# A change to a kernel

A Trainium2 kernel in raw Bass for eight cores. Each change is traced through the code before it is run; then its result is given, and at the end why.

## The inputs

From the reference program:

~~~python
D_MODEL = 1024
BATCH = 8
SEQ = 4096
DEPTH = 1
CHUNK = 64
N_LEFT_CHUNKS = 8
BAND = (N_LEFT_CHUNKS + 1) * CHUNK
D_MIX = D_MODEL
D_ATTN = D_MIX // 2
HEAD_DIM = 64
N_HEADS = D_ATTN // HEAD_DIM
D_POOL = D_MIX - D_ATTN
POOL_WINDOWS = (2, 4, 8, 16)
N_POOL_GROUPS = len(POOL_WINDOWS)
POOL_GROUP_DIM = D_POOL // N_POOL_GROUPS
REL_CLIP = 128
N_REL = 2 * REL_CLIP + 1
D_FF = 2816
D_IN = 3 * D_ATTN + D_POOL
EPS = 1e-6
NEG_INF = -1e30
def setup_inputs(seed: int = 0) -> dict:
    key = jax.random.key(seed)
    ks = jax.random.split(key, 20)
    f32 = jnp.float32
    L = DEPTH
    def nrm(k, shape, fan_in):
        return jax.random.normal(k, shape, f32) * fan_in ** -0.5
    def gain(k, shape):
        return 1.0 + 0.1 * jax.random.normal(k, shape, f32)
    return {
        "x": jax.random.normal(ks[0], (BATCH, SEQ, D_MODEL), f32),
        "ffn1_norm": gain(ks[1], (L, D_MODEL)),
        "ffn1_w_gate": nrm(ks[2], (L, D_MODEL, D_FF), D_MODEL),
        "ffn1_w_up": nrm(ks[3], (L, D_MODEL, D_FF), D_MODEL),
        "ffn1_w_down": nrm(ks[4], (L, D_FF, D_MODEL), D_FF),
        "mix_norm": gain(ks[5], (L, D_MODEL)),
        "w_in": nrm(ks[6], (L, D_MODEL, D_IN), D_MODEL),
        "q_norm": gain(ks[7], (L, HEAD_DIM)),
        "k_norm": gain(ks[8], (L, HEAD_DIM)),
        "rel_bias": 0.5 * jax.random.normal(ks[9], (L, N_HEADS, N_REL), f32),
        "pool_w": nrm(ks[10], (L, N_POOL_GROUPS, POOL_GROUP_DIM, POOL_GROUP_DIM), POOL_GROUP_DIM),
        "pool_scale": gain(ks[11], (L, D_POOL)),
        "w_out": nrm(ks[12], (L, D_MIX, D_MODEL), D_MIX),
        "ffn2_norm": gain(ks[13], (L, D_MODEL)),
        "ffn2_w_gate": nrm(ks[14], (L, D_MODEL, D_FF), D_MODEL),
        "ffn2_w_up": nrm(ks[15], (L, D_MODEL, D_FF), D_MODEL),
        "ffn2_w_down": nrm(ks[16], (L, D_FF, D_MODEL), D_FF),
        "final_norm": gain(ks[17], (L, D_MODEL)),
    }
~~~

## The kernel

This version passes the check below. Parts that the changes do not touch are left out, as marked.

~~~python
import numpy as np
from contextlib import ExitStack
import concourse.bass as bass
import concourse.mybir as mybir
from concourse.bass_utils import run_bass_kernel_spmd
F32 = mybir.dt.float32
BF16 = mybir.dt.bfloat16
ALU = mybir.AluOpType
AF = mybir.ActivationFunctionType
AX = mybir.AxisListType
D = 1024
DFF = 2816
NFC = DFF // 128
NDC = D // 128
T = 512
NR = 5
EPS = 1e-6
POOL_W = (2, 4, 8, 16)
G1, GM, G2, GF, QG, KG, PSC = 0, 8, 16, 24, 32, 33, 34
GCOL = {"N1": G1, "NM": GM, "N2": G2, "NF": GF}
MASKED = -30000.0
N_REL = 257
UNIT = {"g1": (0, 11), "d1": (11, 8), "in": (19, 4), "out": (23, 2), "g2": (25, 11), "d2": (36, 8)}
COLS = {"g1": 4096, "d1": 2816, "in": 4096, "out": 4096, "g2": 4096, "d2": 2816}
HELD = 6
def stages(NT):
    out = [dict(kind="NX", norm=("N1", 0))]
    out.append(dict(kind="GU", f=1, t=0, fin=[], sq=[(("N1", 1), 10)]))
    out.append(dict(kind="D", f=1, t=0, norm=("N1", 1)))
    out.append(dict(kind="GU", f=1, t=1, fin=[(("NM", 0), 2)], sq=[]))
    out.append(dict(kind="P", t=0, norm=None))
    out.append(dict(kind="DA", f=1, t=1, a=0, norm=None, hold=True))
    out.append(dict(kind="W", t=0))
    out.append(dict(kind="DT", f=1, t=1, norm=("N2", 0)))
# ... lines 35 to 39 left out
        out.append(dict(kind="GU", f=2, t=i - 1, fin=fin, sq=sq))
        out.append(dict(kind="P", t=i, norm=("N1", i + 1) if more else None))
        out.append(dict(kind="DA", f=2, t=i - 1, a=i, norm=("N1", i + 1) if more else None, hold=not more))
# ... lines 43 to 51 left out
    out.append(dict(kind="NX", norm=("NF", NT - 1)))
    return out
def build_program(S):
    NT = S // T
# ... lines 56 to 58 left out
    w_h = {
        "g1": dt("wgu1", [11, 128, 4096], F32, kind="ExternalInput").ap(),
        "d1": dt("wd1", [8, 128, 2816], F32, kind="ExternalInput").ap(),
        "in": dt("win", [4, 128, 4096], F32, kind="ExternalInput").ap(),
        "out": dt("wout", [2, 128, 4096], F32, kind="ExternalInput").ap(),
        "g2": dt("wgu2", [11, 128, 4096], F32, kind="ExternalInput").ap(),
# ... lines 65 to 69 left out
    invc_h = dt("invc", [128, 64], F32, kind="ExternalInput").ap()
    bias_h = dt("biasT", [128, 8 * 320], F32, kind="ExternalInput").ap()
    rows_h = dt("rows", [128, 136 + 8 * N_REL], F32, kind="ExternalInput").ap()
    y_h = dt("y", [NT, 128, NDC * T], F32, kind="ExternalOutput").ap()
    sc_h = dt("scratch", [44, 128, 4096], BF16, kind="Internal").ap()
# ... lines 75 to 77 left out
    units, first_unit = [], {}
    n_gu = n_d = 0
    for s_, st_ in enumerate(plan):
# ... lines 81 to 112 left out
    uses, cast, copied, copy_of = {}, [], [], {}
    copies_in_slot = [0] * NR
    copy_count = {}
    for n, u in enumerate(units):
        k = uses.get(u, 0)
        uses[u] = k + 1
        at = {"g1": 1 + u[1] % 3, "d1": 1 + u[1] % 3, "g2": u[1] % 3, "d2": u[1] % 3}.get(u[0], u[1] % 2)
        cast.append(k <= at)
        copied.append(k == at)
        if k == at:
            copies_in_slot[n % NR] += 1
            copy_of[u] = (n % NR, 16 * copies_in_slot[n % NR])
        copy_count[n] = copies_in_slot[n % NR]
    landed = {n: 16 * sum(cast[m] == cast[n] for m in range(n % NR, n + 1, NR)) for n in range(len(units))}
    def a_units(i):
        return 16 if i == 0 else 20
    def a_base(i):
        return 0 if i == 0 else 16 + 20 * (i - 1)
    def a_unit(i, n):
        per = a_units(i) // 4
        return n // per, (4, 0, 1, 2, 3)[n % per]
    def pair_end(i, n):
        return n % (a_units(i) // 4) == a_units(i) // 4 - 1
    def d_groups(i):
        if i == 0:
            return [13 if n % 4 == 0 else 6 for n in range(16)] + [8]
        if i == NT - 1:
            return [11 if n % 5 == 0 else 5 for n in range(20)] + [8]
        return [12] + [12 if n % 5 == 0 else 7 for n in range(1, 20)] + [16]
    def chunks_done(i, n):
        g = d_groups(i)
        return range(sum(g[:n]) // NFC, sum(g[:n + 1]) // NFC)
    with ExitStack() as es:
        E = es.enter_context
        sb = lambda name, shape, dtype: E(nc.sbuf_tensor(name, shape, dtype))
# ... lines 148 to 152 left out
        V = sb("V", [128, 8, 4, 3, 64], BF16)
        qz = sb("qz", [128, 4, 2, T], BF16)
        tab = sb("tab", [128, 8, 320], F32)
        PT = sb("PT", [128, 4, 2, T], BF16)
        ub = sb("ub", [128, 2, 16 + T], F32)
        tails = sb("tails", [128, 4, 16], F32)
# ... lines 159 to 168 left out
        epsc = sb("epsc", [128, 2], F32)
# ... lines 170 to 172 left out
        invc = sb("invc_s", [128, 4, 16], F32)
        gd = sb("gd", [128, 8], F32)
        ps = E(nc.psum_tensor("ps", [128, 4096], F32))
        rows = xt[:, 2].rearrange("p c t -> p (c t)")[:, 0:136 + 8 * N_REL]
        sem = lambda name: E(nc.semaphore(name))
        s_prm, s_c, s_c16 = sem("prm"), sem("const"), sem("const16")
        s_w = [sem(f"w{s}") for s in range(NR)]
        s_wc = [sem(f"wc{s}") for s in range(NR)]
        s_cp = [sem(f"cp{s}") for s in range(NR)]
        s_x0 = [sem(f"x0_{c}") for c in range(4)]
        s_x = [sem(f"x{b}") for b in range(3)]
        s_y = [sem(f"y{b}") for b in range(3)]
        p_gate, p_up, p_down = sem("p_gate"), sem("p_up"), sem("p_down")
        p_u, p_qk, p_ones, p_v, p_pool = sem("p_u"), sem("p_qk"), sem("p_ones"), sem("p_v"), sem("p_pool")
        p_s, p_pv, p_out, p_sum = sem("p_s"), sem("p_pv"), sem("p_out"), sem("p_sum")
        a_silu, a_u, a_sq, a_ln, a_rr = sem("a_silu"), sem("a_u"), sem("a_sq"), sem("a_ln"), sem("a_rr")
        a_v, a_pool, a_exp, a_dln, a_den = sem("a_v"), sem("a_pool"), sem("a_exp"), sem("a_dln"), sem("a_den")
        a_nsq, a_nln, a_rstd = sem("a_nsq"), sem("a_nln"), sem("a_rstd")
        v_set, v_guard = sem("v_set"), sem("v_guard")
        v_hid, v_res, v_mres = sem("v_hid"), sem("v_res"), sem("v_mres")
        v_add, v_h = sem("v_add"), sem("v_h")
        v_tree, v_dT, v_qk, v_bias, v_o = sem("v_tree"), sem("v_dT"), sem("v_qk"), sem("v_bias"), sem("v_o")
        block = E(nc.Block())
        bank = lambda b: ps[:, b * 512:(b + 1) * 512]
        SETUP = 7
        TREE = (2, 3, 4, 5)
        def wslot(n, cols):
            return wr[:, n % NR, 0:cols]
        def w_sem(n):
            return (s_wc if cast[n] else s_w)[n % NR]
        def freed(n):
            s_ = max(s for s in first_unit if first_unit[s] <= n and plan[s]["kind"] not in ("NX",))
            st_, k = plan[s_], n - first_unit[s_]
            if st_["kind"] == "GU":
                return p_up, 22 * gu_no[s_] + 2 * k + 2
            if st_["kind"] in ("D", "DA"):
                return p_down, 8 * d_no[s_] + k + 1
            if st_["kind"] == "DT":
                return p_down, 8 * d_no[s_] + HELD + k + 1
            if st_["kind"] == "P":
                return ((p_u, 4 * st_["t"] + 4), (p_qk, 8 * st_["t"] + 4), (p_qk, 8 * st_["t"] + 8),
                        (p_v, 4 * st_["t"] + 4))[k]
            return p_out, 8 * st_["t"] + 4 * k + 4
        def h_done(nm):
            kind, k = h_reader[nm]
            return (p_up, 22 * k + 22) if kind == "GU" else (p_v, 4 * k + 4)
        def tensor_program(e):
            def token_sums(nm):
                q = norm_no[nm]
                e.wait_ge(v_add, 7 * q + 7)
                if q >= 1:
                    e.wait_ge(a_nln, q)
                e.matmul(bank(7), lhsT=onesf[:], rhs=nacc[:, q % 2, :], start=True, stop=True).then_inc(p_sum, 1)
            def gate_up(s_, st_):
                g, n0 = gu_no[s_], first_unit[s_]
                nm = ("N1" if st_["f"] == 1 else "N2", st_["t"])
                h, q = hT[:, h_slot[nm]], norm_no[nm]
                before = plan[s_ - 1]["kind"]
                if before not in ("NX", "DT"):
                    e.wait_ge(v_h, 8 * q + 8)
                prev_d = [d for s, d in d_no.items() if s < s_]
                prev_a = [p["a"] for p in plan[:s_] if p["kind"] == "DA"]
                j0 = 0
                if before == "NX":
                    w = wslot(n0, 4096).rearrange("p (m c f) -> p m c f", m=2, c=NDC)
                    e.wait_ge(w_sem(n0), landed[n0])
                    for c in range(NDC):
                        e.wait_ge(v_h, 8 * q + c + 1)
                        for j in range(2):
                            ins = e.matmul(bank(j), lhsT=w[:, 0, c, j * 128:j * 128 + 128], rhs=h[:, c, :], start=(c == 0),
                                           stop=(c == NDC - 1))
                            if c == NDC - 1:
                                ins.then_inc(p_gate, 1)
                            ins = e.matmul(bank(2 + j), lhsT=w[:, 1, c, j * 128:j * 128 + 128], rhs=h[:, c, :],
                                           start=(c == 0), stop=(c == NDC - 1))
                            if c == NDC - 1:
                                ins.then_inc(p_up, 1)
                    j0 = 2
                for j in range(j0, NFC):
                    n = n0 + j // 2
                    w = wslot(n, 4096).rearrange("p (m c f) -> p m c f", m=2, c=NDC)
                    lo = (j % 2) * 128
                    if j >= 2:
                        e.wait_ge(a_silu, 22 * g + j - 1)
                    elif prev_d:
                        e.wait_ge(v_res, 8 * max(prev_d) + 7 + j)
                    if j % 2 == 0:
                        e.wait_ge(w_sem(n), landed[n])
                    for c in range(NDC):
                        if j == 0 and before == "DT":
                            e.wait_ge(v_h, 8 * q + c + 1)
                        ins = e.matmul(bank(j % 2), lhsT=w[:, 0, c, lo:lo + 128], rhs=h[:, c, :], start=(c == 0),
                                       stop=(c == NDC - 1))
                    ins.then_inc(p_gate, 1)
                    if j >= 2:
                        e.wait_ge(v_hid, 22 * g + j - 1)
                    elif prev_a:
                        e.wait_ge(v_o, 8 * max(prev_a) + 7 + j)
                    for c in range(NDC):
                        ins = e.matmul(bank(2 + j % 2), lhsT=w[:, 1, c, lo:lo + 128], rhs=h[:, c, :], start=(c == 0),
                                       stop=(c == NDC - 1))
                    ins.then_inc(p_up, 1)
                    for fin, j1 in st_["fin"]:
                        if j == j1:
                            token_sums(fin)
            def down_mm(s_, m):
# ... lines 279 to 281 left out
                if fc == 0:
                    e.wait_ge(w_sem(n), landed[n])
                    if dc >= 2:
                        e.wait_ge(v_res, 8 * d_no[s_] + dc - 1)
# ... lines 286 to 293 left out
            def down(s_, st_):
                for m in range(8 * NFC):
                    down_mm(s_, m)
                    if m == NFC + 10 and st_["norm"] is not None:
                        token_sums(st_["norm"])
            def down_held(s_, st_):
                for m in range(HELD * NFC, 8 * NFC):
                    down_mm(s_, m)
                    if m == HELD * NFC + 14:
                        token_sums(st_["norm"])
            def projections(s_, st_):
                i, n0 = st_["t"], first_unit[s_]
                nm = ("NM", i)
                if i == 0:
                    e.wait_ge(s_c16, 32)
                    e.wait_ge(v_set, SETUP)
                h = hT[:, h_slot[nm]]
                e.wait_ge(v_h, 8 * norm_no[nm] + 8)
                g = max(gu_no[s] for s in gu_no if s < s_)
                for fu in range(4):
                    n = n0
                    w = wslot(n, 4096).rearrange("p (k c f) -> p k c f", k=4, c=NDC)
                    if fu == 0:
                        e.wait_ge(w_sem(n), landed[n])
                    if fu >= 2:
                        e.wait_ge(a_u, 4 * i + fu - 1)
# ... lines 320 to 329 left out
                for fq in range(9):
                    if fq < 8:
                        n = n0 + 1 + fq // 4
                        w = wslot(n, 4096).rearrange("p (k c f) -> p k c f", k=4, c=NDC)
                        if fq % 4 == 0:
                            e.wait_ge(w_sem(n), landed[n])
                        if fq >= 4:
                            e.wait_ge(v_qk, 8 * i + fq - 3)
                        for c in range(NDC):
                            ins = e.matmul(bank(fq % 4), lhsT=w[:, fq % 4, c, :], rhs=h[:, c, :], start=(c == 0),
# ... lines 340 to 368 left out
            def score_blocks(i, b):
                own, prev = i % 2, (i + 1) % 2
                if b == 4:
                    return [(own, 0, 0, 512)]
                if b == 3:
                    return [(prev, 3, 0, 512)]
                out = [(own, b + 1, (b + 1) * 128, 512)]
                return out if i == 0 else [(prev, b, 0, (b + 1) * 128)] + out
# ... lines 377 to 389 left out
                        ins = e.matmul(bank(4 + 2 * (n % 2) + half)[:, lo:hi], lhsT=kT[:, hp, k0:k0 + 128],
                                       rhs=qz[:, hp, half, lo:hi], start=True, stop=True)
                ins.then_inc(p_s, 1)
            def weighted(i, n):
                hp, b = a_unit(i, n)
                e.wait_ge(a_exp, a_base(i) + n + 1)
                if b == 4 and hp > 0:
                    e.wait_ge(v_o, 8 * i + 2 * hp)
                blocks = score_blocks(i, b)
                for half in range(2):
                    for m, (par, r, lo, hi) in enumerate(blocks):
                        v = V[:, 4 * par + r, hp].rearrange("p k d -> p (k d)")
                        ins = e.matmul(bank(2 + half)[:, lo:hi], lhsT=v[:, half * 64:half * 64 + 128],
                                       rhs=PT[:, n % 4, half, lo:hi], start=(b == 4),
                                       stop=(pair_end(i, n) and m == len(blocks) - 1), skip_group_check=True)
                ins.then_inc(p_pv, 1)
            def down_attention(s_, st_):
# ... lines 407 to 418 left out
            def out_projection(s_, st_):
                i, n0 = st_["t"], first_unit[s_]
                e.wait_ge(v_o, 8 * i + 6)
                e.wait_ge(a_pool, 4 * i + 4)
                def out_mm(dc, fc, first, last):
                    w = wslot(n0 + dc // 4, 4096).rearrange("p (k c f) -> p k c f", k=4, c=8)
                    ins = e.matmul(bank(4 + dc % 2), lhsT=w[:, dc % 4, fc, :], rhs=apT[:, fc, :], start=first, stop=last)
                    if last:
                        ins.then_inc(p_out, 1)
                e.wait_ge(w_sem(n0), landed[n0])
                for dc in range(2):
                    for fc in (4, 5, 6, 7, 0, 1, 2):
                        out_mm(dc, fc, fc == 4, False)
                e.wait_ge(v_o, 8 * i + 8)
                for dc in range(2):
                    out_mm(dc, 3, False, True)
                for dc in range(2, NDC):
                    if dc == 4:
                        e.wait_ge(w_sem(n0 + 1), landed[n0 + 1])
                    e.wait_ge(v_mres, 8 * i + dc - 1)
                    for fc in range(8):
                        out_mm(dc, fc, fc == 0, fc == 7)
# ... lines 441 to 456 left out
        def scalar_program(e):
            def square(nm, c):
                q, t = norm_no[nm], nm[1]
                if c == 0:
                    if q >= 2:
                        e.wait_ge(p_sum, q - 1)
                    dst = nacc[:, q % 2, :]
                else:
                    m = 7 * q + c - 1
                    if m >= 2:
                        e.wait_ge(v_add, m - 1)
                    dst = nsq[:, m % 2, :]
                e.activation(out=dst, in_=xt[:, t % 3, c, :], func=AF.Square).then_inc(a_nsq, 1)
            def root(nm):
                q = norm_no[nm]
                e.wait_ge(p_sum, q + 1)
                if q >= 2:
                    e.wait_ge(v_h, 8 * (q - 1))
                e.activation(out=rstd[:, q % 2, :], in_=bank(7), func=AF.Ln, scale=1.0 / D,
                             bias=epsc[:, 0:1]).then_inc(a_nln, 1)
                e.wait_ge(a_nln, q + 1)
                e.activation(out=rstd[:, q % 2, :], in_=rstd[:, q % 2, :], func=AF.Exp, scale=-0.5).then_inc(a_rstd, 1)
            def gate_up(s_, st_):
                g = gu_no[s_]
                for j in range(NFC):
                    e.wait_ge(p_gate, 22 * g + j + 1)
                    if 22 * g + j >= 2:
                        e.wait_ge(v_hid, 22 * g + j - 1)
                    e.activation(out=sg[:, j % 2, :], in_=bank(j % 2), func=AF.Silu).then_inc(a_silu, 1)
                    for nm, j1 in st_["fin"]:
                        if j == j1 + 2:
                            root(nm)
                    for nm, j1 in st_["sq"]:
                        if j == j1 and nm[0] == "N1":
                            e.wait_ge(s_x[nm[1] % 3], 16 * (nm[1] // 3 + (nm[1] % 3 != 0)))
                        if j1 <= j < j1 + NDC:
                            square(nm, j - j1)
            def down_held(s_, st_):
                root(st_["norm"])
            def square_chunk(s_, st_, dc):
                e.wait_ge(v_res, 8 * d_no[s_] + dc + 1)
                square(("NM" if st_["f"] == 1 else "NF", st_["t"]), dc)
            def down(s_, st_):
                for dc in range(NDC):
                    square_chunk(s_, st_, dc)
                    if dc == 0 and st_["norm"] is not None:
                        root(st_["norm"])
            def projections(s_, st_):
                i = st_["t"]
                for fu in range(4):
                    e.wait_ge(p_u, 4 * i + fu + 1)
                    if 4 * i + fu >= 2:
                        e.wait_ge(v_dT, 4 * i + fu - 1)
                    e.activation(out=ub[:, fu % 2, 16:16 + T], in_=bank(4 + fu % 2), func=AF.Copy).then_inc(a_u, 1)
                    if fu == 0 and st_["norm"] is not None:
                        root(st_["norm"])
                for fq in range(9):
                    if fq < 8:
                        e.wait_ge(p_qk, 8 * i + fq + 1)
                        if 8 * i + fq >= 2:
                            e.wait_ge(p_ones, 8 * i + fq - 1)
                        e.activation(out=sq[:, fq % 2, :], in_=bank(fq % 4), func=AF.Square).then_inc(a_sq, 1)
                    if fq >= 1:
                        r = fq - 1
                        n = 8 * i + r
                        e.wait_ge(p_ones, n + 1)
                        if r >= 2:
                            e.wait_ge(v_qk, n - 1)
                        elif i > 0:
                            e.wait_ge(v_o, 8 * i)
                        e.activation(out=rr[:, r % 2, :], in_=bank(6 + r % 2), func=AF.Ln, scale=1.0 / 64,
                                     bias=epsc[:, 0:1]).then_inc(a_ln, 1)
                        e.wait_ge(a_ln, n + 1)
                        e.activation(out=rr[:, r % 2, :], in_=rr[:, r % 2, :], func=AF.Exp, scale=-0.5).then_inc(a_rr, 1)
                for ts in range(4):
                    e.wait_ge(p_v, 4 * i + ts + 1)
                    e.activation(out=V[:, 4 * (i % 2) + ts, :, 0:3:2, :],
                                 in_=bank(4 + ts % 2).rearrange("p (a e d) -> p a e d", a=4, e=2),
                                 func=AF.Copy).then_inc(a_v, 1)
                    e.wait_ge(p_pool, 4 * i + ts + 1)
                    e.activation(out=apT[:, 4 + ts, :], in_=bank(6 + ts % 2), func=AF.Copy,
                                 scale=prm[:, PSC + ts:PSC + ts + 1]).then_inc(a_pool, 1)
            def exp_scores(i, n):
                hp, b = a_unit(i, n)
                k = a_base(i) + n
                e.wait_ge(v_bias, k + 1)
                if k >= 4:
                    e.wait_ge(p_pv, k - 3)
                lo = (b + 1) * 128 if i == 0 and b < 3 else 0
                pair = ps[:, (4 + 2 * (n % 2)) * 512:(6 + 2 * (n % 2)) * 512].rearrange("p (e t) -> p e t", e=2)
                e.activation(out=PT[:, n % 4, :, lo:T], in_=pair[:, :, lo:T], func=AF.Exp, scale=0.125,
                             bias=gd[:, 7:8]).then_inc(a_exp, 1)
            def denominators(i, hp):
                e.wait_ge(p_pv, a_base(i) + (hp + 1) * (a_units(i) // 4))
                k = 4 * i + hp
                if hp >= 2:
                    e.wait_ge(v_o, 8 * i + 2 * (hp - 1))
                else:
                    e.wait_ge(v_qk, 8 * i + 8)
                e.activation(out=rr[0:64, hp % 2, :], in_=bank(2)[64:128, :], func=AF.Ln).then_inc(a_dln, 1)
                e.activation(out=rr[64:128, hp % 2, :], in_=bank(3)[0:64, :], func=AF.Ln).then_inc(a_dln, 1)
                e.wait_ge(a_dln, 2 * k + 2)
                e.activation(out=rr[:, hp % 2, :], in_=rr[:, hp % 2, :], func=AF.Exp, scale=-1.0).then_inc(a_den, 1)
            def down_attention(s_, st_):
                i = st_["a"]
                exp_scores(i, 0)
                exp_scores(i, 1)
                for n in range(a_units(i) + 1):
                    for dc in chunks_done(i, n):
                        if not st_["hold"]:
                            square_chunk(s_, st_, dc)
                    if n < a_units(i) and pair_end(i, n):
                        denominators(i, a_unit(i, n)[0])
                    if n + 2 < a_units(i):
                        exp_scores(i, n + 2)
            def out_projection(s_, st_):
                i = st_["t"]
                for dc in range(NDC):
                    e.wait_ge(v_mres, 8 * i + dc + 1)
                    square(("N2", i), dc)
# ... lines 577 to 600 left out
        def vector_program(e):
            def add_square(nm, c):
                if c == 0:
                    return
                q = norm_no[nm]
                m = 7 * q + c - 1
                e.wait_ge(a_nsq, 8 * q + c + 1)
                if c >= 2:
                    e.wait_ge(v_add, m)
                e.tensor_tensor(out=nacc[:, q % 2, :], in0=nacc[:, q % 2, :], in1=nsq[:, m % 2, :],
                                op=ALU.add).then_inc(v_add, 1)
            def normed(nm, c):
                q, t = norm_no[nm], nm[1]
                col = GCOL[nm[0]] + c
                if c == 0:
                    e.wait_ge(a_rstd, q + 1)
                    if nm[0] != "NF" and h_before[nm] is not None:
                        done, val = h_done(h_before[nm])
                        e.wait_ge(done, val)
                src = xt[:, t % 3, c, :]
                dst = src if nm[0] == "NF" else hT[:, h_slot[nm], c, :]
                e.scalar_tensor_tensor(out=dst, in0=src, scalar=prm[:, col:col + 1], in1=rstd[:, q % 2, :], op0=ALU.mult,
                                       op1=ALU.mult).then_inc(v_h, 1)
            def gate_up(s_, st_):
                g = gu_no[s_]
                prev_d = [d for s, d in d_no.items() if s < s_]
                for j in range(NFC):
                    e.wait_ge(p_up, 22 * g + j + 1)
                    e.wait_ge(a_silu, 22 * g + j + 1)
                    if j == 0 and prev_d:
                        e.wait_ge(p_down, 8 * max(prev_d) + 8)
                    e.tensor_tensor(out=hid[:, j, :], in0=sg[:, j % 2, :], in1=bank(2 + j % 2), op=ALU.mult).then_inc(v_hid, 1)
                    for nm, j1 in st_["fin"]:
                        if j1 + 3 <= j < j1 + 7:
                            normed(nm, 2 * (j - j1 - 3))
                            normed(nm, 2 * (j - j1 - 3) + 1)
                    for nm, j1 in st_["sq"]:
                        if j1 <= j < j1 + NDC:
                            add_square(nm, j - j1)
                    if s_ == 1 and j >= 18:
                        table_part(j - 18)
            def table_part(k):
                c3 = rows[:, 128:136]
                rel = rows[:, 136:136 + 8 * N_REL].rearrange("p (h r) -> p h r", h=8)
                if k == 0:
                    e.wait_ge(s_c, 48)
                    e.wait_ge(v_set, SETUP)
                    for h in range(8):
                        ins = e.tensor_scalar(out=tab[:, h, :], in0=tab[:, h, :], scalar1=c3[:, h:h + 1], scalar2=8.0,
                                              op0=ALU.subtract, op1=ALU.mult)
                    ins.then_inc(v_guard, 1)
                elif k == 1:
                    e.tensor_tensor(out=rel, in0=rel, in1=c3.unsqueeze(2).broadcast_to([128, 8, N_REL]),
                                    op=ALU.subtract).then_inc(v_guard, 1)
                    e.tensor_tensor(out=rows[:, 0:64], in0=rows[:, 0:64], in1=rows[:, 64:128],
                                    op=ALU.mult).then_inc(v_guard, 1)
                elif k == 2:
                    e.wait_ge(v_guard, 3)
                    e.tensor_reduce(out=gd[:, 0:1], in_=rel, axis=AX.XY, op=ALU.max)
                    e.tensor_reduce(out=gd[:, 1:2], in_=rows[:, 0:64], axis=AX.X, op=ALU.max)
                    e.tensor_reduce(out=gd[:, 2:3], in_=rows[:, 0:64], axis=AX.X, op=ALU.min).then_inc(v_guard, 1)
                else:
                    e.wait_ge(v_guard, 4)
                    e.tensor_scalar(out=gd[:, 3:4], in0=gd[:, 2:3], scalar1=-1.0, scalar2=None,
                                    op0=ALU.mult).then_inc(v_guard, 1)
                    e.wait_ge(v_guard, 5)
                    e.tensor_tensor(out=gd[:, 4:5], in0=gd[:, 1:2], in1=gd[:, 3:4], op=ALU.max).then_inc(v_guard, 1)
                    e.wait_ge(v_guard, 6)
                    e.scalar_tensor_tensor(out=gd[:, 5:6], in0=gd[:, 4:5], scalar=8.0, in1=gd[:, 0:1], op0=ALU.mult,
                                           op1=ALU.add).then_inc(v_guard, 1)
                    e.wait_ge(v_guard, 7)
                    e.tensor_scalar(out=gd[:, 6:7], in0=gd[:, 5:6], scalar1=-1.0, scalar2=60.0, op0=ALU.mult,
                                    op1=ALU.add).then_inc(v_guard, 1)
                    e.wait_ge(v_guard, 8)
                    e.tensor_scalar(out=gd[:, 7:8], in0=gd[:, 6:7], scalar1=0.0, scalar2=None,
                                    op0=ALU.min).then_inc(v_guard, 1)
            def down_held(s_, st_):
                for c in range(NDC):
                    normed(st_["norm"], c)
                    if c == 3:
                        residual(s_, st_, HELD)
                residual(s_, st_, HELD + 1)
            def residual(s_, st_, dc):
                e.wait_ge(p_down, 8 * d_no[s_] + dc + 1)
                xs = xt[:, st_["t"] % 3, dc, :]
                e.scalar_tensor_tensor(out=xs, in0=bank(dc % 2), scalar=0.5, in1=xs, op0=ALU.mult,
                                       op1=ALU.add).then_inc(v_res, 1)
            def down(s_, st_):
                nm = ("NM" if st_["f"] == 1 else "NF", st_["t"])
                for dc in range(NDC):
                    residual(s_, st_, dc)
                    if st_["norm"] is not None and 2 <= dc < 6:
                        normed(st_["norm"], 2 * (dc - 2))
                        normed(st_["norm"], 2 * (dc - 2) + 1)
                    add_square(nm, dc)
            def window_means(i, g):
                W_ = 16 + T
                A, B = ptmp[:, 0, :], ptmp[:, 1, :]
                U = ub[:, g % 2, :]
                t0 = sum(TREE[k] + 2 for k in range(g)) + 22 * i + (2 * g if i == 0 else 8)
                if t0 > 0:
                    e.wait_ge(v_tree, t0)
                e.tensor_copy(out=U[:, 0:16], in_=tails[:, g, :]).then_inc(v_tree, 1)
                e.wait_ge(a_u, 4 * i + g + 1)
                e.wait_ge(v_tree, t0 + 1)
                e.tensor_copy(out=tails[:, g, :], in_=U[:, T:T + 16]).then_inc(v_tree, 1)
                e.tensor_tensor(out=A[:, 1:W_], in0=U[:, 1:W_], in1=U[:, 0:W_ - 1], op=ALU.add).then_inc(v_tree, 1)
                Sx = A
                t0 += 3
                if g >= 1:
                    e.wait_ge(v_tree, t0)
                    e.tensor_tensor(out=B[:, 3:W_], in0=A[:, 3:W_], in1=A[:, 1:W_ - 2], op=ALU.add).then_inc(v_tree, 1)
                    Sx = B
                if g >= 2:
                    e.wait_ge(v_tree, t0 + 1)
                    e.tensor_tensor(out=A[:, 7:W_], in0=B[:, 7:W_], in1=B[:, 3:W_ - 4], op=ALU.add).then_inc(v_tree, 1)
                    Sx = A
                if g >= 3:
                    e.wait_ge(v_tree, t0 + 2)
                    e.tensor_tensor(out=B[:, 15:W_], in0=A[:, 15:W_], in1=A[:, 7:W_ - 8], op=ALU.add).then_inc(v_tree, 1)
                    Sx = B
                t0 += g
                e.wait_ge(v_tree, t0)
                dst = apT[:, 4 + g, :]
                if i == 0:
                    e.tensor_tensor(out=ptmp2[:], in0=Sx[:, 16:32], in1=invc[:, g, :], op=ALU.mult).then_inc(v_tree, 1)
                    e.wait_ge(v_tree, t0 + 1)
                    e.tensor_tensor(out=dst[:, 0:16], in0=ptmp2[:], in1=U[:, 16:32], op=ALU.subtract).then_inc(v_tree, 1)
                    t0 += 2
                lo = 16 if i == 0 else 0
                e.scalar_tensor_tensor(out=dst[:, lo:T], in0=Sx[:, 16 + lo:W_], scalar=1.0 / POOL_W[g],
                                       in1=U[:, 16 + lo:W_], op0=ALU.mult, op1=ALU.subtract).then_inc(v_tree, 1)
                e.wait_ge(v_tree, t0 + 1)
                e.engine_nop().then_inc(v_dT, 1)
            def projections(s_, st_):
                i = st_["t"]
                for g in range(4):
                    window_means(i, g)
                for fq in range(8):
                    e.wait_ge(a_rr, 8 * i + fq + 1)
                    pb = bank(fq % 4)
                    if fq < 4:
                        e.scalar_tensor_tensor(out=qz[0:64, fq, 0, :], in0=pb[0:64], scalar=prm[0:64, QG:QG + 1],
                                               in1=rr[0:64, fq % 2, :], op0=ALU.mult, op1=ALU.mult)
                        e.scalar_tensor_tensor(out=qz[64:128, fq, 1, :], in0=pb[64:128], scalar=prm[64:128, QG:QG + 1],
                                               in1=rr[64:128, fq % 2, :], op0=ALU.mult, op1=ALU.mult).then_inc(v_qk, 1)
                    else:
                        e.scalar_tensor_tensor(out=kT[:, fq - 4, (i % 2) * T:(i % 2) * T + T], in0=pb,
                                               scalar=prm[:, KG:KG + 1], in1=rr[:, fq % 2, :], op0=ALU.mult,
                                               op1=ALU.mult).then_inc(v_qk, 1)
            def bias(i, n):
# ... lines 752 to 765 left out
                ins.then_inc(v_bias, 1)
            def heads_scaled(i, hp):
                e.wait_ge(a_den, 4 * i + hp + 1)
                e.tensor_tensor(out=apT[0:64, hp, :], in0=bank(2)[0:64, :], in1=rr[0:64, hp % 2, :],
                                op=ALU.mult).then_inc(v_o, 1)
                e.tensor_tensor(out=apT[64:128, hp, :], in0=bank(3)[64:128, :], in1=rr[64:128, hp % 2, :],
                                op=ALU.mult).then_inc(v_o, 1)
            def down_attention(s_, st_):
                i = st_["a"]
# ... lines 775 to 793 left out
            def out_projection(s_, st_):
                i = st_["t"]
                for dc in range(NDC):
                    e.wait_ge(p_out, 8 * i + dc + 1)
                    xs = xt[:, i % 3, dc, :]
                    e.tensor_tensor(out=xs, in0=bank(4 + dc % 2), in1=xs, op=ALU.add).then_inc(v_mres, 1)
                    if dc > 0:
                        add_square(("N2", i), dc - 1)
                add_square(("N2", i), NDC - 1)
            e.memset(epsc[:], EPS).then_inc(v_set, 1)
            e.memset(onesf[:], 1.0).then_inc(v_set, 1)
            e.wait_ge(s_prm, 16)
            for s_, st_ in enumerate(plan):
                if st_["kind"] == "NX":
                    if s_ == 0:
                        for c in range(1, NDC):
                            add_square(("N1", 0), c)
                    for c in range(NDC):
                        normed(st_["norm"], c)
                    if s_ == 0:
                        e.memset(V[:, :, :, 1, :], 1.0).then_inc(v_set, 1)
                        e.memset(qz[0:64, :, 1, :], 0.0).then_inc(v_set, 1)
                        e.memset(qz[64:128, :, 0, :], 0.0).then_inc(v_set, 1)
                        e.memset(tails[:], 0.0).then_inc(v_set, 1)
                        e.memset(gd[:], 0.0).then_inc(v_set, 1)
                elif st_["kind"] == "GU":
                    gate_up(s_, st_)
                elif st_["kind"] == "D":
                    down(s_, st_)
                elif st_["kind"] == "DT":
                    down_held(s_, st_)
                elif st_["kind"] == "P":
                    projections(s_, st_)
                elif st_["kind"] == "DA":
                    down_attention(s_, st_)
                else:
                    out_projection(s_, st_)
        def gpsimd_program(e):
            for n, (kind, k) in enumerate(units):
                if not cast[n]:
                    continue
                if n >= NR:
                    done, val = freed(n - NR)
                    e.wait_ge(done, val)
                    if copy_count[n - NR] > 0:
                        e.wait_ge(s_cp[n % NR], 16 * copy_count[n - NR])
                e.dma_start(out=wslot(n, COLS[kind]), in_=w_h[kind][k]).then_inc(s_wc[n % NR], 16)
                if n == 0:
                    for c in range(4):
                        e.wait_ge(s_x0[c], 16)
                if n == NR:
                    e.dma_start(out=bdiag[:], in_=cb_h[:, :]).then_inc(s_c16, 16)
                    e.dma_start(out=poolw[:].rearrange("p g d -> p (g d)"), in_=poolw_h[:, :]).then_inc(s_c16, 16)
        def sync_program(e):
            def load_x(t):
                if t >= 3:
                    e.wait_ge(s_y[t % 3], 16 * (t // 3))
                e.dma_start(out=xt[:, t % 3], in_=x_h[t].rearrange("p (c t) -> p c t", c=NDC)).then_inc(s_x[t % 3], 16)
            def store_y(t):
                e.wait_ge(v_h, 8 * norm_no[("NF", t)] + 8)
                e.dma_start(out=y_h[t].rearrange("p (c t) -> p c t", c=NDC), in_=xt[:, t % 3]).then_inc(s_y[t % 3], 16)
            e.dma_start(out=prm[:], in_=prm_h[:, :]).then_inc(s_prm, 16)
            for c in range(4):
                e.dma_start(out=xt[:, 0, 2 * c:2 * c + 2, :],
                            in_=x_h[0].rearrange("p (c t) -> p c t", c=NDC)[:, 2 * c:2 * c + 2, :]).then_inc(s_x0[c], 16)
            e.wait_ge(p_up, 2)
            load_x(1)
            e.wait_ge(p_up, 8)
            e.dma_start(out=rows, in_=rows_h[:, :]).then_inc(s_c, 16)
            e.dma_start(out=tab[:].rearrange("p h q -> p (h q)"), in_=bias_h[:, :]).then_inc(s_c, 16)
            e.dma_start(out=invc[:].rearrange("p g t -> p (g t)"), in_=invc_h[:, :]).then_inc(s_c, 16)
            for s_, st_ in enumerate(plan):
                if st_["kind"] == "GU" and st_["f"] == 1 and st_["t"] == 1:
                    e.wait_ge(v_guard, 4)
                    load_x(2)
                if st_["kind"] == "W" and 0 < st_["t"] < NT - 1:
                    store_y(st_["t"] - 1)
                n1 = first_unit[s_ + 1] if s_ + 1 < len(plan) else len(units)
                for n in range(first_unit[s_], n1):
                    kind, k = units[n]
                    if st_["kind"] == "D" and st_["f"] == 1 and st_["t"] >= 2 and k == 3 and st_["t"] + 1 < NT:
                        load_x(st_["t"] + 1)
                    if st_["kind"] == "D" and st_["t"] == NT - 1 and st_["f"] == 2 and k == 3:
                        store_y(NT - 2)
                    src = wslot(n, COLS[kind])
                    row = sc_h[UNIT[kind][0] + k][:, 0:COLS[kind]]
                    if copied[n]:
                        e.wait_ge(w_sem(n), landed[n])
                        e.dma_start(out=row, in_=src).then_inc(s_cp[n % NR], 16)
                    elif not cast[n]:
                        done, val = freed(n - NR)
                        e.wait_ge(done, val)
                        if copy_count[n - NR] > 0:
                            e.wait_ge(s_cp[n % NR], 16 * copy_count[n - NR])
                        cs, cv = copy_of[units[n]]
                        e.wait_ge(s_cp[cs], cv)
                        e.dma_start(out=src, in_=row).then_inc(s_w[n % NR], 16)
            t = NT - 1
            for c in range(0, NDC, 2):
                e.wait_ge(v_h, 8 * norm_no[("NF", t)] + c + 2)
                e.dma_start(out=y_h[t].rearrange("p (c t) -> p c t", c=NDC)[:, c:c + 2, :],
                            in_=xt[:, t % 3, c:c + 2, :]).then_inc(s_y[t % 3], 16)
            for b in range(3):
                e.wait_ge(s_y[b], 16 * ((NT - b + 2) // 3 + (3 if b == (NT - 1) % 3 else 0)))
        @block.sync
        def _(e):
            sync_program(e)
        @block.gpsimd
        def _(e):
            gpsimd_program(e)
        @block.scalar
        def _(e):
            scalar_program(e)
        @block.vector
        def _(e):
            vector_program(e)
        @block.tensor
        def _(e):
            tensor_program(e)
    return nc
def host_consts(q_norm, k_norm, rel_bias, pool_w, pool_scale, ffn1_norm, mix_norm, ffn2_norm, final_norm):
# ... lines 915 to 918 left out
    prm[:, QG] = np.tile(np.asarray(q_norm, f32), 2)
    prm[:, KG] = np.tile(np.asarray(k_norm, f32), 2)
# ... lines 921 to 923 left out
    invc = np.zeros((128, 4, 16), f32)
# ... lines 925 to 929 left out
    tab = np.zeros((8, 128, 320), f32)
# ... lines 931 to 936 left out
    row = np.concatenate([np.asarray(q_norm, f32), np.asarray(k_norm, f32), rb[:, N_REL - 1], rb.reshape(-1)])
    rows = np.ascontiguousarray(np.broadcast_to(row[None, :], (128, row.size)))
    pw = np.ascontiguousarray(np.asarray(pool_w, f32).transpose(1, 0, 2)).reshape(128, 512)
    return dict(prm=prm, cb=cb, invc=invc.reshape(128, 64), biasT=biasT, rows=rows, poolw=pw)
def gate_up_units(wg, wu):
    w = np.stack([np.asarray(wg, np.float32), np.asarray(wu, np.float32)])
    w = w.reshape(2, 8, 128, 11, 256).transpose(3, 2, 0, 1, 4)
    return np.ascontiguousarray(w).reshape(11, 128, 4096)
def down_units(wd):
    w = np.asarray(wd, np.float32).reshape(22, 128, 8, 128).transpose(2, 1, 0, 3)
    return np.ascontiguousarray(w).reshape(8, 128, 2816)
def in_units(w):
    w = np.asarray(w, np.float32)
    out = []
    for lo in (1536, 0, 512):
        out.append(w[:, lo:lo + 512].reshape(8, 128, 4, 128).transpose(1, 2, 0, 3).reshape(128, 4096))
    out.append(w[:, 1024:1536].reshape(8, 128, 512).transpose(1, 0, 2).reshape(128, 4096))
    return np.ascontiguousarray(np.stack(out))
def out_units(w):
    w = np.asarray(w, np.float32).reshape(8, 128, 2, 4, 128).transpose(2, 1, 3, 0, 4)
    return np.ascontiguousarray(w).reshape(2, 128, 4096)
_NC_CACHE = {}
def make_in_maps(inputs, S):
# ... lines 960 to 968 left out
    NT = S // T
# ... lines 970 to 974 left out
def kernel(**inputs):
    inputs = {k: np.asarray(v) for k, v in inputs.items()}
    B, S, _ = inputs["x"].shape
    if S not in _NC_CACHE:
# ... lines 979 to 988 left out
~~~

## The check

Each version is built for the chip and then run in the instruction-level simulator with its race detector on. The run must end, and the outputs must be finite and agree with the reference within bounds. A version can fail by a data race, a semaphore race, a deadlock, NaN or inf, wrong values, a read of memory that it has not written, or a refusal by the build. The simulator fills memory that was never written with NaN and refuses most reads of bytes that still belong to an earlier tile.

## Change 1, to the kernel above

~~~diff
--- before.py
+++ after.py
@@ -116,7 +116,7 @@
     for n, u in enumerate(units):
         k = uses.get(u, 0)
         uses[u] = k + 1
-        at = {"g1": 1 + u[1] % 3, "d1": 1 + u[1] % 3, "g2": u[1] % 3, "d2": u[1] % 3}.get(u[0], u[1] % 2)
+        at = {"g1": 2 + u[1] % 3, "d1": 2 + u[1] % 3, "g2": 1 + u[1] % 3, "d2": 1 + u[1] % 3}.get(u[0], 1 + u[1] % 2)
         cast.append(k <= at)
         copied.append(k == at)
         if k == at:
@@ -135,10 +135,10 @@
         return n % (a_units(i) // 4) == a_units(i) // 4 - 1
     def d_groups(i):
         if i == 0:
-            return [13 if n % 4 == 0 else 6 for n in range(16)] + [8]
+            return [19 if n % 4 == 0 else 4 for n in range(16)] + [8]
         if i == NT - 1:
-            return [11 if n % 5 == 0 else 5 for n in range(20)] + [8]
-        return [12] + [12 if n % 5 == 0 else 7 for n in range(1, 20)] + [16]
+            return [15 if n % 5 == 0 else 4 for n in range(20)] + [8]
+        return [20 if n % 5 == 0 else 5 for n in range(20)] + [16]
     def chunks_done(i, n):
         g = d_groups(i)
         return range(sum(g[:n]) // NFC, sum(g[:n + 1]) // NFC)
@@ -176,6 +176,7 @@
         rows = xt[:, 2].rearrange("p c t -> p (c t)")[:, 0:136 + 8 * N_REL]
         sem = lambda name: E(nc.semaphore(name))
         s_prm, s_c, s_c16 = sem("prm"), sem("const"), sem("const16")
+        s_w0 = sem("w0_first")
         s_w = [sem(f"w{s}") for s in range(NR)]
         s_wc = [sem(f"wc{s}") for s in range(NR)]
         s_cp = [sem(f"cp{s}") for s in range(NR)]
@@ -189,12 +190,13 @@
         a_v, a_pool, a_exp, a_dln, a_den = sem("a_v"), sem("a_pool"), sem("a_exp"), sem("a_dln"), sem("a_den")
         a_nsq, a_nln, a_rstd = sem("a_nsq"), sem("a_nln"), sem("a_rstd")
         v_set, v_guard = sem("v_set"), sem("v_guard")
+        g_set = sem("g_set")
         v_hid, v_res, v_mres = sem("v_hid"), sem("v_res"), sem("v_mres")
         v_add, v_h = sem("v_add"), sem("v_h")
         v_tree, v_dT, v_qk, v_bias, v_o = sem("v_tree"), sem("v_dT"), sem("v_qk"), sem("v_bias"), sem("v_o")
         block = E(nc.Block())
         bank = lambda b: ps[:, b * 512:(b + 1) * 512]
-        SETUP = 7
+        SETUP = 4
         TREE = (2, 3, 4, 5)
         def wslot(n, cols):
             return wr[:, n % NR, 0:cols]
@@ -235,8 +237,10 @@
                 j0 = 0
                 if before == "NX":
                     w = wslot(n0, 4096).rearrange("p (m c f) -> p m c f", m=2, c=NDC)
-                    e.wait_ge(w_sem(n0), landed[n0])
+                    e.wait_ge(s_w0, 16)
                     for c in range(NDC):
+                        if c == NDC // 2:
+                            e.wait_ge(w_sem(n0), landed[n0])
                         e.wait_ge(v_h, 8 * q + c + 1)
                         for j in range(2):
                             ins = e.matmul(bank(j), lhsT=w[:, 0, c, j * 128:j * 128 + 128], rhs=h[:, c, :], start=(c == 0),
@@ -306,7 +310,7 @@
                 nm = ("NM", i)
                 if i == 0:
                     e.wait_ge(s_c16, 32)
-                    e.wait_ge(v_set, SETUP)
+                    e.wait_ge(g_set, 3)
                 h = hT[:, h_slot[nm]]
                 e.wait_ge(v_h, 8 * norm_no[nm] + 8)
                 g = max(gu_no[s] for s in gu_no if s < s_)
@@ -393,10 +397,10 @@
             def weighted(i, n):
                 hp, b = a_unit(i, n)
                 e.wait_ge(a_exp, a_base(i) + n + 1)
-                if b == 4 and hp > 0:
-                    e.wait_ge(v_o, 8 * i + 2 * hp)
                 blocks = score_blocks(i, b)
                 for half in range(2):
+                    if b == 4 and hp > 0:
+                        e.wait_ge(v_o, 8 * i + 2 * hp - 1 + half)
                     for m, (par, r, lo, hi) in enumerate(blocks):
                         v = V[:, 4 * par + r, hp].rearrange("p k d -> p (k d)")
                         ins = e.matmul(bank(2 + half)[:, lo:hi], lhsT=v[:, half * 64:half * 64 + 128],
@@ -497,6 +501,8 @@
                 e.wait_ge(v_res, 8 * d_no[s_] + dc + 1)
                 square(("NM" if st_["f"] == 1 else "NF", st_["t"]), dc)
             def down(s_, st_):
+                if st_["f"] == 2:
+                    e.activation(out=epsc[:, 1:2], in_=epsc[:, 0:1], func=AF.Ln)
                 for dc in range(NDC):
                     square_chunk(s_, st_, dc)
                     if dc == 0 and st_["norm"] is not None:
@@ -637,7 +643,7 @@
                     for nm, j1 in st_["sq"]:
                         if j1 <= j < j1 + NDC:
                             add_square(nm, j - j1)
-                    if s_ == 1 and j >= 18:
+                    if s_ == 3 and j >= 18:
                         table_part(j - 18)
             def table_part(k):
                 c3 = rows[:, 128:136]
@@ -734,9 +740,11 @@
                 e.engine_nop().then_inc(v_dT, 1)
             def projections(s_, st_):
                 i = st_["t"]
-                for g in range(4):
+                for g in range(3):
                     window_means(i, g)
                 for fq in range(8):
+                    if fq == 4:
+                        window_means(i, 3)
                     e.wait_ge(a_rr, 8 * i + fq + 1)
                     pb = bank(fq % 4)
                     if fq < 4:
@@ -802,6 +810,8 @@
                 add_square(("N2", i), NDC - 1)
             e.memset(epsc[:], EPS).then_inc(v_set, 1)
             e.memset(onesf[:], 1.0).then_inc(v_set, 1)
+            e.memset(tails[:], 0.0).then_inc(v_set, 1)
+            e.memset(gd[:], 0.0).then_inc(v_set, 1)
             e.wait_ge(s_prm, 16)
             for s_, st_ in enumerate(plan):
                 if st_["kind"] == "NX":
@@ -810,12 +820,6 @@
                             add_square(("N1", 0), c)
                     for c in range(NDC):
                         normed(st_["norm"], c)
-                    if s_ == 0:
-                        e.memset(V[:, :, :, 1, :], 1.0).then_inc(v_set, 1)
-                        e.memset(qz[0:64, :, 1, :], 0.0).then_inc(v_set, 1)
-                        e.memset(qz[64:128, :, 0, :], 0.0).then_inc(v_set, 1)
-                        e.memset(tails[:], 0.0).then_inc(v_set, 1)
-                        e.memset(gd[:], 0.0).then_inc(v_set, 1)
                 elif st_["kind"] == "GU":
                     gate_up(s_, st_)
                 elif st_["kind"] == "D":
@@ -829,8 +833,14 @@
                 else:
                     out_projection(s_, st_)
         def gpsimd_program(e):
+            for half, x_part, landing in ((0, 1, s_w0), (1, 3, s_wc[0])):
+                e.wait_ge(s_x0[x_part], 16)
+                c0 = half * NDC // 2
+                e.dma_start(out=wslot(0, 4096).rearrange("p (m c f) -> p m c f", m=2, c=NDC)[:, :, c0:c0 + NDC // 2],
+                            in_=w_h["g1"][0].rearrange("p (m c f) -> p m c f", m=2, c=NDC)[:, :, c0:c0 + NDC // 2]
+                            ).then_inc(landing, 16)
             for n, (kind, k) in enumerate(units):
-                if not cast[n]:
+                if n == 0 or not cast[n]:
                     continue
                 if n >= NR:
                     done, val = freed(n - NR)
@@ -838,10 +848,12 @@
                     if copy_count[n - NR] > 0:
                         e.wait_ge(s_cp[n % NR], 16 * copy_count[n - NR])
                 e.dma_start(out=wslot(n, COLS[kind]), in_=w_h[kind][k]).then_inc(s_wc[n % NR], 16)
-                if n == 0:
-                    for c in range(4):
-                        e.wait_ge(s_x0[c], 16)
                 if n == NR:
+                    e.memset(V[:, :, :, 1, :], 1.0).then_inc(g_set, 1)
+                    e.wait_ge(g_set, 1)
+                    e.memset(qz[0:64, :, 1, :], 0.0).then_inc(g_set, 1)
+                    e.wait_ge(g_set, 2)
+                    e.memset(qz[64:128, :, 0, :], 0.0).then_inc(g_set, 1)
                     e.dma_start(out=bdiag[:], in_=cb_h[:, :]).then_inc(s_c16, 16)
                     e.dma_start(out=poolw[:].rearrange("p g d -> p (g d)"), in_=poolw_h[:, :]).then_inc(s_c16, 16)
         def sync_program(e):
@@ -858,12 +870,13 @@
                             in_=x_h[0].rearrange("p (c t) -> p c t", c=NDC)[:, 2 * c:2 * c + 2, :]).then_inc(s_x0[c], 16)
             e.wait_ge(p_up, 2)
             load_x(1)
-            e.wait_ge(p_up, 8)
-            e.dma_start(out=rows, in_=rows_h[:, :]).then_inc(s_c, 16)
-            e.dma_start(out=tab[:].rearrange("p h q -> p (h q)"), in_=bias_h[:, :]).then_inc(s_c, 16)
-            e.dma_start(out=invc[:].rearrange("p g t -> p (g t)"), in_=invc_h[:, :]).then_inc(s_c, 16)
             for s_, st_ in enumerate(plan):
                 if st_["kind"] == "GU" and st_["f"] == 1 and st_["t"] == 1:
+                    e.wait_ge(p_up, 24)
+                    e.dma_start(out=rows, in_=rows_h[:, :]).then_inc(s_c, 16)
+                    e.dma_start(out=tab[:].rearrange("p h q -> p (h q)"), in_=bias_h[:, :]).then_inc(s_c, 16)
+                    e.dma_start(out=invc[:].rearrange("p g t -> p (g t)"), in_=invc_h[:, :]).then_inc(s_c, 16)
+                if st_["kind"] == "GU" and st_["f"] == 2 and st_["t"] == 0:
                     e.wait_ge(v_guard, 4)
                     load_x(2)
                 if st_["kind"] == "W" and 0 < st_["t"] < NT - 1:
@@ -875,19 +888,21 @@
                         load_x(st_["t"] + 1)
                     if st_["kind"] == "D" and st_["t"] == NT - 1 and st_["f"] == 2 and k == 3:
                         store_y(NT - 2)
-                    src = wslot(n, COLS[kind])
-                    row = sc_h[UNIT[kind][0] + k][:, 0:COLS[kind]]
-                    if copied[n]:
-                        e.wait_ge(w_sem(n), landed[n])
-                        e.dma_start(out=row, in_=src).then_inc(s_cp[n % NR], 16)
-                    elif not cast[n]:
+                    if not cast[n]:
                         done, val = freed(n - NR)
                         e.wait_ge(done, val)
                         if copy_count[n - NR] > 0:
                             e.wait_ge(s_cp[n % NR], 16 * copy_count[n - NR])
                         cs, cv = copy_of[units[n]]
                         e.wait_ge(s_cp[cs], cv)
-                        e.dma_start(out=src, in_=row).then_inc(s_w[n % NR], 16)
+                        e.dma_start(out=wslot(n, COLS[kind]), in_=sc_h[UNIT[kind][0] + k][:, 0:COLS[kind]]
+                                    ).then_inc(s_w[n % NR], 16)
+                    m = n - 3
+                    if m >= 0 and copied[m]:
+                        kind, k = units[m]
+                        e.wait_ge(w_sem(m), landed[m])
+                        e.dma_start(out=sc_h[UNIT[kind][0] + k][:, 0:COLS[kind]], in_=wslot(m, COLS[kind])
+                                    ).then_inc(s_cp[m % NR], 16)
             t = NT - 1
             for c in range(0, NDC, 2):
                 e.wait_ge(v_h, 8 * norm_no[("NF", t)] + c + 2)
~~~

### Trace

1. Hunks in order.
 a. `at` rises by one for every unit kind; this touches `cast`, `copied`, `copy_of`, `copy_count` and `landed`.
 b. `d_groups` gets new splits of the down matmuls among the attention units.
 c. New semaphores `s_w0` and `g_set`; `SETUP` goes from 7 to 4.
 d. The first gate_up waits `s_w0` first, then `w_sem(n0)` at c == 4.
 e. `projections` on the tensor queue waits `g_set` 3 instead of `v_set` 7.
 f. `weighted` waits `v_o` per half (banks 2 and 3).
 g. Scalar `down` with f == 2 adds an Ln into `epsc[:, 1:2]`.
 h. `table_part` moves from stage 1 to stage 3.
 i. `window_means(i, 3)` moves to fq == 4.
 j. `tails` and `gd` memsets move to the start of the vector stream; the `V` and `qz` memsets move to gpsimd.
 k. Weight unit 0 is loaded in two halves.
 l. On sync, constant loads move to stage 3, `load_x(2)` to GU f=2 t=0, and copies to three units later.

2. First weight unit. Half 0 covers c 0..3 of both m and increments `s_w0` to 16; half 1 covers c 4..7 and increments `s_wc[0]` to 16. `landed[0]` is 16 with `cast[0]` true, so `w_sem(0)` is `s_wc[0]`. Tensor reads c = 0..3 after `e.wait_ge(s_w0, 16)` and c = 4..7 after the wait at c == 4. The loop skips n == 0, so no third increment arrives. Both DMAs cast fp32 to bf16 and come from gpsimd, which the Trainium skill's DMA page requires of a casting DMA. Every byte read is covered.

3. Does the removed wait on all four `s_x0` parts matter? Gpsimd reads no x bytes, so the x waits there only pace the loads. They cannot hang, since sync issues all four parts after only `prm`.

4. Memsets. `v_set` now counts epsc 1, onesf 2, tails 3, gd 4, which matches `SETUP = 4`. `table_part(0)` waits it before `gd` is written, and it precedes `window_means(0, 0)`, which reads `tails`. On gpsimd, at n == 5, `V` is set, then the two `qz` parts, with a `g_set` wait between each. Unit 5 is a first use, so `cast[5]` holds and the block is reached; `freed(0)` asks for `p_up` 2, which needs only unit 0. All targets are SBUF.

5. Can scalar or vector write `V` or `qz` while gpsimd sets them? The bytes are disjoint (`0:3:2` against index 1; the opposite halves of qz). They are ordered as well: scalar's V write waits `p_v`, and vector's qz write waits `a_rr`, which follows `p_ones`. Both follow tensor's `e.wait_ge(g_set, 3)` in the first P.

6. Table timing. Sync at stage 3 waits `p_up` 24: stage 1 gives 22, and j = 0 and 1 of stage 3 give two more. These need x(1), already issued, and units cast by gpsimd. Vector reaches `table_part(0)` at j = 18 and waits `s_c` 48, the three loads. `invc` is first read in P t=0, after that wait on the same engine.

7. `rows` lies in `xt[:, 2]`. Its last readers are the reduces of k == 2, whose last one brings `v_guard` to 4; `load_x(2)` waits for 4, now at GU f=2 t=0. The first user of x(2) on scalar waits `s_x[2]` at 16*(0+1) = 16. The stage lines around it are partly left out, but `P` with t=1 and the `DA` after it carry norm N1 of tile 2, and both follow this GU. `bias`, which reads `tab`, is left out; its program position still follows stage 3.

8. Copies. At loop n sync loads n if not cast, then copies m = n-3. A load into the slot of n-5 waits `16 * copy_count[n - NR]`; that copy was issued at loop n-2, before. Gpsimd loading n waits for the same copy, with sync needing only loop n-2 to go by. Could two copies on one `s_cp` be in flight together? The copy of m+5 waits `landed[m+5]`, and that load waited for the copy of m, so no. Reloads wait `copy_of`, raised only by an earlier use.

9. Does the delay hang sync at a stage head? At `store_y` before unit n0, copies up to n0-4 are out, so every unit up to n0-1 can load (it needs the copy of at most n0-6). The stages before W therefore finish. The largest `at` is 4, and with 8 tiles the last use is k = 7, so no copy falls within the final three units. Before GU f=2 t=0 no unit has k == at, since d1 and g1 start at 2 and in/out have only k = 0. The `p_up` 24 wait holds back no copy.

10. `d_groups` sums. i == 0: 4*19 + 12*4 + 8 = 132 = 6*22. Last: 4*15 + 16*4 + 8 = 132. Middle: 4*20 + 16*5 + 16 = 176 = 8*22. All agree with HELD or eight chunks.

11. Does a larger group make tensor wait on a residual that vector has not reached? Chunk dc needs `v_res` of dc-2. Middle: chunk 2 starts at matmul 44 in group 5, residual 0 belongs to group 1; chunk 3 at 66 in group 7, residual 1 to group 5; chunk 7 at 154 in group 18, residual 5 to group 15. For i == 0, chunk 4 at 88 lies in group 10 and residual 2 in group 8; chunk 5 in 12 against 10. For the last, chunk 5 lies in 16 against 13. The gap is at least two groups throughout. Tensor and vector orders in `down_attention` are left out, but scalar's printed two-ahead `exp_scores` fits that gap.

12. `weighted`. For hp = 1, half 0 waits 8i+1: the first `heads_scaled` of hp 0, which reads bank 2. Half 1 waits 8i+2, the read of bank 3. Scalar's Ln reads of both banks precede `a_den`, which `heads_scaled` waits. For hp = 3 the values are 8i+5 and 8i+6. No wait is short, and vector reading bank 3 while tensor writes bank 2 is allowed by the Trainium skill's PSUM page, since different banks do not collide.

13. `window_means(i, 3)` keeps g order, so the `t0` sums for `v_tree` hold. Scalar's fu = 3 needs `v_dT` 4i+2, given by g 0 and 1, so scalar reaches the q/k loop without g = 3. Next tile's fu = 1 writes `ub[:, 1]` after `v_dT` 4i+4. Tensor's pool matmuls are partly left out; scalar takes `p_pool` after the q/k loop, and banks 6 and 7 serve the ones matmuls until then, which places them late. No cycle shows.

14. The Ln into `epsc[:, 1:2]` reads column 0, set by vector long before and reached through `p_sum`. It writes a column no printed line reads. Operands are legal.

15. Weighing: the riskiest new access is the reuse of a weight slot under the later copy, closed by `e.wait_ge(s_cp[n % NR], 16 * copy_count[n - NR])`. Next is the late `window_means(i, 3)`, resting on partly unseen tensor order. No printed line yields a fault, so the forecast is a pass.

Verdict before the run: it passes the check (chance of passing: 82 in 100).

### Result

The version passed the check. It also gave the right result on a Trainium2 chip.

## Why change 1 passed

A near version failed with a data race:

~~~text
RaceCondition: Serialization hazard (Pool instruction with Q7 core 4 writing SBUF partitions 64-79 then Pool instruction with Q7 core 0 writing SBUF partitions 64-79): the earlier instruction is Pool instruction #12 and engine Pool is only synchronized with Pool instructions through #4 when the current instruction issues; two Q7 cores both reading, or both writing, the same 16 SBUF partitions at the same time can corrupt data and hang the Pool engine (seen on trn2 hardware). Make the Pool engine wait for the earlier instruction's completion before it issues the current one.
Earlier instruction:
[cut]
~~~

From that version to this one:

~~~diff
--- before.py
+++ after.py
@@ -851,5 +851,7 @@
                 if n == NR:
                     e.memset(V[:, :, :, 1, :], 1.0).then_inc(g_set, 1)
+                    e.wait_ge(g_set, 1)
                     e.memset(qz[0:64, :, 1, :], 0.0).then_inc(g_set, 1)
+                    e.wait_ge(g_set, 2)
                     e.memset(qz[64:128, :, 0, :], 0.0).then_inc(g_set, 1)
                     e.dma_start(out=bdiag[:], in_=cb_h[:, :]).then_inc(s_c16, 16)
~~~

The riskiest place is the move of the `V` and `qz` memsets from vector to gpsimd. The `V` memset starts at partition 0, so Q7 core 4 writes partitions 64-79. `qz[64:128]` starts at partition 64, and cores are counted from the operand's start, so core 0 writes those same partitions. The tensors differ; the partitions do not.

The Trainium skill's GPSIMD page says consecutive Pool instructions do not hold the cores back from each other. The message adds that two cores writing the same 16 partitions at once can corrupt data and hang the engine. That rule decides the case.

In the near version the three memsets were issued with no wait between them, and the message names core 4 then core 0 on partitions 64-79. The pair is likely the `V` memset and `qz[64:128]`; the instruction text is cut.

`e.wait_ge(g_set, 1)` stands before both `qz` memsets, so Pool has waited for `V` to finish. `qz[0:64]` gives cores 0 to 3 the partitions they already held under `V`, and it shares none with `qz[64:128]`. By this rule the second wait separates no overlapping pair; a version with only the first wait was not run. Before the change these memsets ran on vector, so no Q7 core took part.

The trace in hindsight. The forecast was right. Step 4 came nearest: it saw the three memsets "with a `g_set` wait between each", but it did not ask which Q7 cores write partitions 64-79, so it never said why that wait is needed. Step 5 asked only about vector and scalar, and step 15 ranked weight-slot reuse as riskiest. The group sums 132, 132 and 176 and the smallest gap of two groups recount correctly. Steps 7, 11 and 13 leaned on left-out lines of `stages`, `down_attention` and `projections`; step 9 took 8 tiles from `SEQ`. The pass settles in the simulator the doubts about sync, group order and the late `window_means(i, 3)`; the result states a right output on the chip.

To carry over. When Pool compute instructions with different start partitions follow one another, map the Q7 cores from each operand's start, and look for a completion wait wherever two different cores meet on the same 16 partitions, even in different tensors.
